# A change to a kernel

A Trainium2 kernel in Tile. Each change is traced through the code before it is run; then its result is given, and at the end why.

## The inputs

From the reference program:

~~~python
D_MODEL = 1024
BATCH = 1
SEQ = 512
DEPTH = 2
CHUNK = 64
Q_BLOCK = 128
PLE_DIM = 256
MLA_HEADS = 4
MLA_NOPE = 64
MLA_ROPE = 32
MLA_V = 64
MLA_Q_RANK = 192
MLA_KV_RANK = 128
ROPE_THETA = 10000.0
DIFF_HEADS = 4
DIFF_QK = 64
DIFF_V = 2 * DIFF_QK
SB_HEADS = 4
SB_D = 64
REL_BUCKETS = 32
REL_MAX_DIST = 128
N_EXPERTS = 16
N_GROUPS = 4
EXPERTS_PER_GROUP = N_EXPERTS // N_GROUPS
TOP_K = 2
D_EXPERT = 512
MLA_IN = MLA_Q_RANK + MLA_KV_RANK + MLA_ROPE
DIFF_IN = 2 * DIFF_HEADS * 2 * DIFF_QK + DIFF_HEADS * DIFF_V
SB_IN = 3 * SB_HEADS * SB_D
D_IN = MLA_IN + DIFF_IN + SB_IN
D_MIX = MLA_HEADS * MLA_V + DIFF_HEADS * DIFF_V + SB_HEADS * SB_D
DEEPNORM_ALPHA = (2 * DEPTH) ** 0.25
DEEPNORM_BETA = (8 * DEPTH) ** -0.25
EPS = 1e-5
NEG_INF = -1e30
kernel_name = "hybrid_chunk_causal_mla_diff_stickbreak_moe"
~~~

The reference program's inputs, by name, type and shape:

~~~text
x: float32 [1, 512, 1024]
p: float32 [2, 1, 512, 256]
positions: int32 [1, 512]
w_in: float32 [2, 1024, 2656]
mla_q_norm: float32 [2, 192]
mla_w_uq: float32 [2, 192, 384]
mla_kv_norm: float32 [2, 128]
mla_w_ukv: float32 [2, 128, 512]
diff_lambda_q1: float32 [2, 64]
diff_lambda_k1: float32 [2, 64]
diff_lambda_q2: float32 [2, 64]
diff_lambda_k2: float32 [2, 64]
diff_subln: float32 [2, 128]
rel_bias: float32 [32, 4]
w_o: float32 [2, 1024, 1024]
ln1_g: float32 [2, 1024]
ln1_b: float32 [2, 1024]
router_w: float32 [1024, 16]
router_b: float32 [16]
w_gate: float32 [2, 16, 1024, 512]
w_up: float32 [2, 16, 1024, 512]
w_down: float32 [2, 16, 512, 1024]
ple_proj: float32 [2, 256, 1024]
ple_gate: float32 [2, 1024, 1024]
ln2_g: float32 [2, 1024]
ln2_b: float32 [2, 1024]
~~~

## The kernel

This version passes the check below. Parts that the changes do not touch are left out, as marked.

~~~python
import math
from contextlib import ExitStack
from fractions import Fraction
import concourse.bass as bass
import concourse.tile as tile
from concourse import mybir
from concourse._compat import with_exitstack
F32 = mybir.dt.float32
F32R = mybir.dt.float32r
BF = mybir.dt.bfloat16
I32 = mybir.dt.int32
U32 = mybir.dt.uint32
AF = mybir.ActivationFunctionType
OP = mybir.AluOpType
AX = mybir.AxisListType
NEG = -1e30
EPS = 1e-5
L, S, D, NT = 2, 512, 1024, 4
NE, DE = 16, 512
ALPHA = (2 * L) ** 0.25
LINE = 640
CAP = 112
B_AT = (1152, 512, 768, 0)
STEPS = [(None, 15), (-90, 14), (-63, 13), (-45, 12), (-31, 11), (-22, 10), (-15, 9), (-11, 8), (-7, 7), (-6, 6),
         (-5, 5), (-4, 4), (-3, 3), (-2, 2), (-1, 1), (0, 0), (1, 17), (2, 18), (3, 19), (4, 20), (5, 21), (6, 22),
         (7, 23), (8, 24), (12, 25), (16, 26), (23, 27), (32, 28), (46, 29), (64, 30), (91, 31)]
C_ID, C_IOTA = 0, 128
C_COL = 256
# ... lines 29 to 31 left out
C_KEEP = C_T8 + 8
C_STRICT, C_CHUNK, C_TRI = C_KEEP, C_KEEP + 128, C_KEEP + 192
C_ALL = C_TRI + 128
# ... lines 35 to 55 left out
TWO_PI = 2 * Fraction("3.14159265358979323846264338327950288419716939937510582")
def parts(x):
    out = []
    for bits in (9, 21, 48):
        v = Fraction(round(x * 2 ** bits), 2 ** bits)
        out.append(float(v))
        x -= v
    return out
def residue(w):
    x = Fraction(2) ** w
    return x - round(x / TWO_PI) * TWO_PI
@with_exitstack
def tile_kernel(ctx, tc, A, out):
    nc = tc.nc
    V, SC, PE, G = nc.vector, nc.scalar, nc.tensor, nc.gpsimd
    f32 = lambda ap: ap.bitcast(F32)
    one = ctx.enter_context(tc.tile_pool(name="one", bufs=1))
    w2 = ctx.enter_context(tc.tile_pool(name="w2", bufs=5))
    w4 = ctx.enter_context(tc.tile_pool(name="w4", bufs=4))
    sm = ctx.enter_context(tc.tile_pool(name="sm", bufs=4))
    ps = ctx.enter_context(tc.tile_pool(name="ps", bufs=2, space=bass.MemoryType.PSUM))
    dr = ctx.enter_context(tc.tile_pool(name="dr", bufs=1, space=bass.MemoryType.DRAM))
    FLEX = (10, 13)
    MRING = [(4, 6), (14, 15), (5, 7)]
    TEMP = 11
    LAST = 8
    TPOS = 3
    SLOTS = [i for i in range(15) if i not in (*FLEX, TEMP, LAST)]
    RA = one.tile([128, len(SLOTS), 2048], F32R, name="RA")
    NRAW = 3
    RAW = one.tile([128, NRAW, 2048], F32, name="RAW")
    VB = one.tile([128, 4096], F32, name="VB")
    CT = one.tile([128, C_KEEP], F32, name="CT")
    IDB = one.tile([128, 128], BF, name="IDB")
    STB = one.tile([128, 128], BF, name="STB")
    CHB = one.tile([128, 64], BF, name="CHB")
    IOB = one.tile([128, 128], BF, name="IOB")
    TRB = one.tile([128, 128], BF, name="TRB")
    ONB = one.tile([128, 128], BF, name="ONB")
    ONF = one.tile([128, 128], F32, name="ONF")
    MLA_FIRST = (3, 2)
    MLA_REST = "a1 a0 n3 n2 n1 t3 l3 n0 t2 l2 t1 l1 t0 l0"
    LAST_RING = [(14, 12), (5, 7), (0, 2), (1, 3), (4, 6)]
    ON_POOL = (0,)
    HALF = one.tile([128, 8], F32, name="HALF")
    lnp = ctx.enter_context(tc.tile_pool(name="lnp", bufs=1))
    RW = one.tile([128, 8, 32], F32R, name="RW")
    RB = one.tile([128, 16], F32, name="RB")
    ID = CT[:, C_ID:C_ID + 128]
    col = lambda k: CT[:, k:k + 1]
    bias_d = dr.tile([4, 128, 1280], F32, name="bias_d")
    row_d = dr.tile([4, LINE], F32, name="row_d")
    line_d = dr.tile([4, 128, LINE], F32, name="line_d")
    tab_d = dr.tile([3, 16, 512], F32, name="tab_d")
    h1_d = [dr.tile([S, D], F32, name=f"h1_{i}") for i in range(L)]
    h2_d = [dr.tile([S, D], F32, name=f"h2_{i}") for i in range(L)]
    ov_d = [dr.tile([2, 4, NE, 128], I32, name=f"ov_{i}") for i in range(L)]
    over_d = dr.tile([S, D], F32, name="over_d")
    y_d = [dr.tile([S, D], F32, name=f"y_{i}") for i in range(L)]
    def acc(tag="mm"):
        return ps.tile([128, 512], F32, tag=tag, name=tag)
    def trp():
        return ps.tile([128, 4, 128], F32, tag="tr", name="trp")
    def after(later, earlier, wait=mybir.DependencyClass.NoSync):
        for e in earlier:
            tc.add_manual_dep(later.ins, e.ins.name, mybir.DependencyInfo(wait, mybir.DependencyReason.DATA),
                              reason="order")
    def R(slot, off, n, k=None):
        ap = (RA[:, SLOTS.index(slot)] if slot in SLOTS else state[f"slot{slot}"])[:, off:off + n]
        return ap.rearrange("p (k n) -> p k n", k=k) if k else ap
    def bc(src, n):
        return bass.AP(tensor=src.tensor, offset=src.offset, ap=[[0, 128], [1, n]])
    def column(src, n):
        return bass.AP(tensor=src.tensor, offset=src.offset, ap=[[1, n], [1, 1]])
# ... lines 130 to 132 left out
    def take(name, dtype, tag="LN"):
        state[name] = lnp.tile([128, 2048], dtype, name=name, tag=tag)
    state = {"ring": [0, 1, 2], "hold": [], "first": [], "copies": []}
    take("LN", F32)
    def raw_chunk(pieces, n):
        i = state["ring"].pop(0)
        state["ring"].append(i)
        t = (RAW[:, i] if i < NRAW else state[f"raw{i}"])[:, :n]
        for view, src in pieces:
            d = nc.sync.dma_start(view(t), src)
            state["last_load"] = d
            if state["hold"]:
                after(d, state["hold"], mybir.DependencyClass.Sync)
        return t
    def split(src, hi, lo, scale=None):
        if scale is None:
            return [SC.copy(hi, src), V.tensor_sub(lo, src, f32(hi))]
        return [SC.activation(hi, src, AF.Copy, scale=scale),
                V.scalar_tensor_tensor(lo, src, scale, f32(hi), op0=OP.mult, op1=OP.subtract)]
    def convert(raw, pair, n):
        hi, lo = R(pair[0], 0, n), R(pair[1], 0, n)
        for a in range(0, n, 1024):
            b = min(n, a + 1024)
            after(SC.copy(hi[:, a:b], raw[:, a:b]), state["copies"])
            after(V.tensor_sub(lo[:, a:b], raw[:, a:b], f32(hi[:, a:b])), state["first"])
        return hi, lo
    def chunk512(src, pair):
        hi, lo = convert(raw_chunk([(k512, src)], 2048), pair, 2048)
        return k512(hi), k512(lo)
    def mm3(o, sh, sl, mh, ml, start, stop):
        PE.matmul(o, sh, mh, start=start, stop=False)
        PE.matmul(o, sh, ml, start=False, stop=False)
        return PE.matmul(o, sl, mh, start=False, stop=stop)
    HS = (0, 1, 2, 3)
    def hT(part, k):
        return R(HS[2 * part + k // 4], (k % 4) * 512, 512)
    def rows_to_T(row, t, tags=("tr", "tr")):
        subs, his = [], []
        for g in range(2):
            p = acc(tags[g]).rearrange("p (j n) -> p j n", j=4)
            for j in range(4):
                PE.transpose(p[:, j], row[:, tsl(4 * g + j)], ID)
            hi, lo = [R(HS[2 * i + g], 0, 2048, 4)[:, :, tsl(t)] for i in range(2)]
            done = split(p, hi, lo)
            subs.append(done[1])
            his.append(done[0])
        return subs, his
    def base(t, a=0, b=1024):
        return VB[:, t * 1024 + a:t * 1024 + b]
    VD = VB[:, :2048].rearrange("p (t n) -> p t n", t=4)
    VS = VB[:, 2048:3072].rearrange("p (t n) -> p t n", t=4)
    VM = RAW[:, 2, 1024:].rearrange("p (t n) -> p t n", t=4)
    SC.dma_start(CT, A["consts"][:, :C_KEEP])
    masks = w4.tile([128, C_ALL - C_KEEP], F32, name="masks", tag="w4")
# ... lines 187 to 190 left out
    for t in range(NT):
# ... lines 192 to 194 left out
        d = nc.sync.dma_start(place(t), A["x"][0, tsl(t), :])
        after(d, loads[-1:] if t else [])
        loads.append(d)
        if t == 0:
            rows_to_T(place(t), t)
    V.tensor_copy(IDB, ID)
    V.tensor_copy(STB, masks[:, C_STRICT - C_KEEP:C_STRICT - C_KEEP + 128])
    V.tensor_copy(CHB, masks[:, C_CHUNK - C_KEEP:C_CHUNK - C_KEEP + 64])
# ... lines 203 to 207 left out
    W_IN = [A["w_in"][l].rearrange("(k p) c -> p k c", p=128) for l in range(L)]
    def first_chunks(l):
        raw = first_raw if l == 0 else raw_chunk([(k256, W_IN[l][:, :, 2400:2656])], 2048)
        hi, lo = convert(raw, (5, 7), 2048)
        return k256(hi), k256(lo)
    def value_chunks(l):
        return [chunk512(W_IN[l][:, 4 * i:4 * i + 4, 1376:1888], ((4, 6), (5, 7))[i]) for i in range(2)]
    def layer_params(l):
        q = G if l == 0 else nc.sync
        gq = sm.tile([128, 4], F32, name="gq", bufs=1)
        V.memset(gq, 0.0)
# ... lines 219 to 223 left out
        lv = w2.tile([128, 4, 64], F32, name="lv", tag="w2")
# ... lines 225 to 227 left out
        le = sm.tile([128, 2], F32, name="le", bufs=1)
# ... lines 229 to 231 left out
    MAGIC = 1.5 * 2.0 ** 23
    def nearest(o, x, unit):
        V.tensor_scalar(o, x, MAGIC * unit, None, op0=OP.add)
        V.tensor_scalar(o, o, -MAGIC * unit, None, op0=OP.add)
    def axpy(o, x, s, y):
        V.scalar_tensor_tensor(o, x, s, y, op0=OP.mult, op1=OP.add)
    def rotary_tables():
        p64 = w2.tile([128, 64], I32, name="p64", tag="w2")
        G.dma_start(p64, bass.AP(tensor=pos.tensor, offset=pos.offset, ap=[[0, 16], [64, 8], [1, 64]]))
        ag = w4.tile([128, 10, 64], F32, name="ag", tag="w4")
# ... lines 242 to 268 left out
        halfpi = sm.tile([128, 1], F32, name="halfpi", bufs=1)
# ... lines 270 to 277 left out
    def router_weights():
        rwr = w2.tile([128, 8, 16], F32, name="rwr", tag="w2")
        G.dma_start(rwr, A["router_w"].rearrange("(k p) e -> p k e", p=128))
        split(rwr, RW[:, :, :16], RW[:, :, 16:])
        G.dma_start(RB, bc(A["router_b"], 16))
    def bias_lines():
        relb = sm.tile([32, 4], F32, name="relb", bufs=1)
        G.dma_start(relb, A["rel_bias"])
        oneh = w4.tile([32, LINE], F32, name="oneh", tag="w4")
        G.dma_start(oneh, A["onehot"])
        ln = w4.tile([4, LINE], F32, name="ln", tag="w4")
# ... lines 289 to 296 left out
    def position_flag():
        prow = w2.tile([1, 512], I32, name="prow", tag="w2")
        G.dma_start(prow, bass.AP(tensor=pos.tensor, offset=pos.offset, ap=[[512, 1], [1, 512]]))
        it = w2.tile([1, 512], I32, name="it", tag="w2")
        G.iota(it, pattern=[[-1, 512]], base=0, channel_multiplier=0)
        after(V.tensor_tensor(it, it, prow, op=OP.add), state["first"])
        V.tensor_tensor(it, it, prow[:, 0:1].to_broadcast([1, 512]), op=OP.bitwise_xor)
        df = w2.tile([1, 512], F32, name="df", tag="w2")
        V.tensor_scalar(df, it, 0.0, None, op0=OP.not_equal)
        mxd = sm.tile([1, 1], F32, name="mxd", bufs=1)
        V.tensor_reduce(mxd, df, axis=AX.X, op=OP.max)
        flag = sm.tile([1, 1], I32, name="flag", bufs=1)
        V.tensor_copy(flag, mxd)
        return flag
    def relative_bias(flag):
# ... lines 312 to 320 left out
        with cond.Else():
# ... lines 322 to 337 left out
            for qb in range(4):
# ... lines 339 to 342 left out
                for h in range(4):
                    for t, b in STEPS:
                        data = rbc[:, b, h:h + 1].to_broadcast([128, n])
                        if t is None:
                            V.tensor_copy(bt[:, :n], data)
                        else:
                            V.tensor_scalar(rel[:, 1, :n], rel[:, 0, :n], float(t), None, op0=OP.is_ge)
                            V.copy_predicated(bt[:, :n], rel[:, 1, :n].bitcast(U32), data)
                    nc.sync.dma_start(bias_d[h, :, B_AT[qb]:B_AT[qb] + n], bt[:, :n])
    for l in range(L):
# ... lines 353 to 357 left out
        def project_vd():
            vd = value_chunks(l)
            for t in range(NT):
                p = acc()
                for k in range(8):
                    w = vd[k // 4]
                    mm3(p, hT(0, k)[:, tsl(t)], hT(1, k)[:, tsl(t)], w[0][:, k % 4], w[1][:, k % 4], k == 0, k == 7)
                SC.copy(VD[:, t], p)
        def project_vs():
            for t in range(NT):
                p = acc()
                for k in range(8):
                    if l == 0 and k == 4 and t + 1 < NT:
                        state["first"], state["copies"] = rows_to_T(place(t + 1), t + 1)
                    mm3(p[:, :256], hT(0, k)[:, tsl(t)], hT(1, k)[:, tsl(t)], vs[0][:, k], vs[1][:, k], k == 0, k == 7)
                SC.copy(VS[:, t], p[:, :256])
        ring = [(4, 6), (5, 7)]
        def turn(ring=ring):
            ring.append(ring.pop(0))
            return ring[-1]
        def in_chunk(ranges, pair=None):
            n = sum(b - a for a, b in ranges)
            pieces, o = [], 0
            for a, b in ranges:
                pieces.append((lambda t, o=o, m=b - a: t.rearrange("p (k c) -> p k c", k=8)[:, :, o:o + m],
                               W_IN[l][:, :, a:b]))
                o += b - a
            hi, lo = convert(raw_chunk(pieces, 8 * n), pair or turn(), 8 * n)
            return (hi.rearrange("p (k c) -> p k c", k=8), lo.rearrange("p (k c) -> p k c", k=8))
        def proj_T(w, c0):
            p = acc()
            for k in range(8):
                mm3(p, w[0][:, k, c0:c0 + 128], w[1][:, k, c0:c0 + 128], hT(0, k), hT(1, k), k == 0, k == 7)
            return p
        def proj_qk(q0, k0, qslot, kslot, ko, pair=None):
            w = in_chunk([(q0, q0 + 128), (k0, k0 + 128)], pair)
            kl = R(qslot, 1024, 512)
            pq, heads = proj_T(w, 0), []
            for o in range(2):
                rows, others = slice(64 * o, 64 * o + 64), slice(64 - 64 * o, 128 - 64 * o)
                q, k = R(qslot, 512 * o, 512), R(kslot, ko + 512 * o, 512)
                split(pq[rows], q[rows], q[others], 0.125)
                heads.append((q, k, kl, rows, others))
            pk = proj_T(w, 128)
            for q, k, kl, rows, others in heads:
                split(pk[rows], k[rows], kl[rows])
                G.tensor_copy(k[others], f32(k[rows]))
            return heads
        def scores_packed(head, qb):
            q, k, kl, rows, others = head
            s = acc("s")
            n = max(256, 128 * (qb + 1))
            PE.matmul(s[:, :n], q[:, tsl(qb)], k[:, :n], start=True, stop=False)
            PE.matmul(s[:, :n], q[rows, tsl(qb)], kl[rows, :n], start=False, stop=False)
            return s
        def scores(qh, ql, kh, kl, qb, rows):
            s = acc("s")
            n = max(256, 128 * (qb + 1))
            mm3(s[:, :n], qh[:rows, tsl(qb)], ql[:rows, tsl(qb)], kh[:rows, :n], kl[:rows, :n], True, False)
            return s
        def to_PT(P, n, eng):
            p = trp()
            for kb in range(n // 128):
                PE.transpose(p[:, kb], P[:, tsl(kb)], ID)
            pt = w2.tile([128, 512], F32, name="pt", tag="w2")
            src = p.rearrange("p a b -> p (a b)")[:, :n]
            (SC.copy if eng is SC else V.tensor_copy)(pt[:, :n], src)
            return pt
        MIX = [[R(s, o + 512 * i, 512) for i in range(2)]
               for s, o in ((14, 0), (14, 1024), (11, 0), (11, 1024), (9, 0), (9, 1024), (8, 0), (8, 1024))]
        sig, exps = [], []
        def attend_sb(j, heads):
            av = acc("av")
            for qb in range(4):
                n = 128 * (qb + 1)
                pts = []
                for o in range(2):
                    s = scores_packed(heads[o], qb)
                    PE.matmul(s[:, n - 128:n], IDB, STB, start=False, stop=True)
                    E = w4.tile([128, 2, 512], F32, name="E", tag="w4")
                    sig.append(SC.activation(E[:, 1, :n], s[:, :n], AF.Sigmoid, scale=-1.0))
                    sig.append(SC.activation(E[:, 0, :n], s[:, :n], AF.Sigmoid))
                    pr = w2.tile([128, 512], F32, name="pr", tag="w2")
                    rev = E[:, 1, 1:n][:, ::-1]
                    V.tensor_tensor_scan(pr[:, :n - 1][:, ::-1], rev, rev, 1.0, OP.mult, OP.bypass)
                    V.tensor_tensor(E[:, 0, :n - 1], E[:, 0, :n - 1], pr[:, :n - 1], op=OP.mult)
                    pts.append(to_PT(E[:, 0], n, SC))
                for kb in range(qb + 1):
                    for o in range(2):
                        PE.matmul(av[64 * o:64 * o + 64, tsl(qb)], VS[:, kb, (2 * j + o) * 64:(2 * j + o + 1) * 64],
                                  pts[o][:, tsl(kb)], start=kb == 0, stop=kb == qb)
            split(av, MIX[6 + j][0], MIX[6 + j][1])
        nlam = sm.tile([128, 1], F32, name="nlam", bufs=1)
        def attend_diff(h, heads):
            op_ = acc("av").rearrange("p (a b) -> p a b", a=4)
            rz4 = sm.tile([128, 4], F32, name="rz4")
            ss = sm.tile([128, 4], F32, name="ss")
            bias = []
            if h % 2 == 0:
                LN = state["LN"]
                nc.sync.dma_start(LN[:, :1280], bias_d[h])
                bias = [LN[:, B_AT[qb]:B_AT[qb] + 128 * qb + 128] for qb in range(4)]
            else:
                bt = w2.tile([128, 512], F32, name="bt", tag="w2")
                LN = state["LN"]
                nc.sync.dma_start(LN[:, 1280:], bias_d[h, :, :768])
                nc.sync.dma_start(bt, bias_d[h, :, 768:])
                bias = [bt[:, 384:], LN[:, 1792:], bt[:, :384], LN[:, 1280:1792]]
            for qb in range(4):
                n = 128 * (qb + 1)
                E = w4.tile([128, 2, 512], F32, name="E", tag="w4")
                mx = sm.tile([128, 2], F32, name="mx2")
                z = sm.tile([128, 2], F32, name="z2")
                for m in range(2):
                    s = scores_packed(heads[m], qb)
                    PE.matmul(s[:, n - 64:n], IDB, CHB, start=False, stop=True)
                    V.tensor_tensor_reduce(E[:, m, :n], s[:, :n], bias[qb], scale=1.0, scalar=-3.0e38,
                                           op0=OP.add, op1=OP.max, accum_out=mx[:, m:m + 1])
                    nb = sm.tile([128, 1], F32, name="nb2")
                    V.tensor_scalar(nb, mx[:, m:m + 1], -1.0, None, op0=OP.mult)
                    exps.append(SC.activation(E[:, m, :n], E[:, m, :n], AF.Exp, bias=nb, accum_out=z[:, m:m + 1]))
                rz2 = sm.tile([128, 1], F32, name="rz2")
                V.reciprocal(rz2, z[:, 1:2])
                V.reciprocal(rz4[:, qb:qb + 1], z[:, 0:1])
                c = sm.tile([128, 1], F32, name="c")
                V.scalar_tensor_tensor(c, z[:, 0:1], nlam, rz2, op0=OP.mult, op1=OP.mult)
                V.scalar_tensor_tensor(E[:, 0, :n], E[:, 1, :n], c, E[:, 0, :n], op0=OP.mult, op1=OP.add)
                pt = to_PT(E[:, 0], n, SC)
                for kb in range(qb + 1):
                    PE.matmul(op_[:, qb], pt[:, tsl(kb)], VD[:, kb, tsl(h)], start=kb == 0, stop=kb == qb)
            on = w2.tile([128, 4, 128], F32, name="on", tag="w2")
            for qb in range(4):
                SC.activation(on[:, qb], op_[:, qb], AF.Square, scale=rz4[:, qb:qb + 1], accum_out=ss[:, qb:qb + 1])
            vs_ = sm.tile([128, 4], F32, name="vs")
            V.tensor_scalar(vs_, ss, 1.0 / 128, EPS, op0=OP.mult, op1=OP.add)
            fs = sm.tile([128, 4], F32, name="fs")
            G.tensor_tensor(fs, vs_, HALF[:, :4], op=OP.pow)
            V.scalar_tensor_tensor(fs, fs, 1.0 - lam_init, rz4, op0=OP.mult, op1=OP.mult)
            for qb in range(4):
                V.tensor_scalar(on[:, qb], op_[:, qb], fs[:, qb:qb + 1], None, op0=OP.mult)
            def finish(later=[]):
                p = trp()
                for qb in range(4):
                    after(PE.transpose(p[:, qb], on[:, qb], ID), later)
                split(p.rearrange("p a b -> p (a b)"), MIX[2 + h][0], MIX[2 + h][1], gq[:, 3:4])
            return finish
        MQK = [[R(h, 512 * i, 512) for i in range(4)] for h in range(4)]
        cq = [[R(13, 512 * (2 * i + j), 512) for j in range(2)] for i in range(2)]
        ck = [R(10, 512 * j, 512) for j in range(2)]
        qr_hl = [R(10, 1024 + 512 * j, 512) for j in range(2)]
        SWAP = [(i + 16) % 32 for i in range(32)]
        rsq = sm.tile([128, 2, 4], F32, name="rsq", bufs=1)
        m2 = lambda ap: ap.rearrange("p h n -> p (h n)")
        def project_mla():
            wm = in_chunk([(0, 192), (288, 352)])
            wk = in_chunk([(192, 320)])
            pa1 = proj_T(wm, 0)
            split(pa1, cq[0][0], cq[0][1], gq[:, 0:1])
            sq = RAW[:, 2, 1024:].rearrange("p (a n) -> p a n", a=2)
            SC.activation(sq[:, 0], pa1, AF.Square)
            pa2 = proj_T(wm, 128)
            pb = proj_T(wk, 0)
            split(pa2, cq[1][0], cq[1][1], gq[:, 1:2])
            SC.activation(sq[:64, 1], pa2[:64], AF.Square)
            ROPE = RAW[:, 2, :1024].rearrange("p (a n) -> p a n", a=2)
            nc.sync.dma_start(ROPE[:, 0], bass.AP(tensor=tab_d.tensor, offset=tab_d.offset,
                                            ap=[[0, 8], [512, 16], [1, 512]]))
            nc.sync.dma_start(ROPE[:, 1], bass.AP(tensor=tab_d.tensor, offset=tab_d.offset + 8192,
                                            ap=[[0, 4], [8192, 2], [512, 16], [1, 512]]))
            kr = w4.tile([128, 2, 512], F32, name="kr", tag="w4")
            V.stream_shuffle(kr[64:96, 0], pa2[96:128], SWAP)
            V.tensor_tensor(kr[64:96, 1], pa2[96:128], ROPE[96:128, 0], op=OP.mult)
            V.tensor_tensor(kr[64:96, 0], kr[64:96, 0], ROPE[64:96, 1], op=OP.mult)
            V.tensor_add(kr[64:96, 0], kr[64:96, 0], kr[64:96, 1])
            split(kr[64:96, 0], MQK[0][2][64:96], MQK[0][3][64:96])
            for h in range(1, 4):
                G.dma_start(R(h, 1024, 1024)[64:96], R(0, 1024, 1024)[64:96])
            ckg = w2.tile([128, 512], F32, name="ckg", tag="w2")
            SC.activation(ckg, pb, AF.Copy, scale=gq[:, 2:3])
            sqk = w2.tile([128, 512], F32, name="sqk", tag="w2")
            SC.activation(sqk, pb, AF.Square)
            stp = acc("s")
            for t in range(NT):
                PE.matmul(stp[:, 4 + t:5 + t], sqk[:, tsl(t)], ONF[:, :1], start=True, stop=True)
            for t in range(NT):
                PE.matmul(stp[:, t:t + 1], sq[:, 0, tsl(t)], ONF[:, :1], start=True, stop=False)
                PE.matmul(stp[:, t:t + 1], sq[:64, 1, tsl(t)], ONF[:64, :1], start=False, stop=True)
            nv = sm.tile([128, 8], F32, name="nv", bufs=1)
            V.tensor_scalar(nv[:, :4], stp[:, :4], 1.0 / 192, EPS, op0=OP.mult, op1=OP.add)
            V.tensor_scalar(nv[:, 4:], stp[:, 4:8], 1.0 / 128, EPS, op0=OP.mult, op1=OP.add)
            nr = sm.tile([128, 8], F32, name="nr", bufs=1)
            G.tensor_tensor(nr, nv, HALF, op=OP.pow)
            V.tensor_scalar(rsq[:, 0], nr[:, :4], 96 ** -0.5, None, op0=OP.mult)
            V.tensor_scalar(rsq[:, 1], nr[:, :4], -(96 ** -0.5), None, op0=OP.mult)
            dg = w2.tile([128, 4, 128], F32, name="dg", tag="w2")
            for t in range(NT):
                V.tensor_scalar(dg[:, t], ID, nr[:, 4 + t:5 + t], None, op0=OP.mult)
            prb = acc("s")
            PE.matmul(prb, ONF, dg.rearrange("p t n -> p (t n)"), start=True, stop=True)
            V.tensor_tensor(ckg, ckg, prb, op=OP.mult)
            split(ckg, ck[0], ck[1])
            return ROPE
        def up_mla(ROPE):
            uq, ukv = A["mla_w_uq"][l], A["mla_w_ukv"][l]
            raw = raw_chunk([(lambda t: t[:, 0:384], uq[0:128]), (lambda t: t[:64, 384:768], uq[128:192]),
                             (lambda t: t[64:, 384:768], uq[0:64]), (lambda t: t[:, 768:1280], ukv)], 1280)
            UN, UR, UKV = [], [], []
            for s_ in turn():
                u = R(s_, 0, 1280)
                UN.append(u[:, 0:512].rearrange("p (k h n) -> p k h n", k=2, h=4))
                UR.append(u[:, 512:768].rearrange("p (k h n) -> p k h n", k=2, h=4))
                UKV.append(u[:, 768:1280].rearrange("p (s h n) -> p s h n", s=2, h=4))
            rq = raw[:, :768].rearrange("p (k h n) -> p k h n", k=2, h=4)
            for kt in range(2):
                split(rq[:, kt, :, 64:96], UR[0][:, kt], UR[1][:, kt])
                split(rq[:, kt, :, 0:64], UN[0][:, kt], UN[1][:, kt])
            rk = raw[:, 768:].rearrange("p (h s n) -> p s h n", s=2, h=4)
            for i in range(2):
                split(rk[:, i], UKV[0][:, i], UKV[1][:, i])
            p = acc()
            for kt in range(2):
                mm3(p, m2(UR[0][:, kt]), m2(UR[1][:, kt]), cq[kt][0], cq[kt][1], kt == 0, kt == 1)
            qs = RAW[:, 2, 1024:].rearrange("p (a n) -> p a n", a=2)
            V.stream_shuffle(qs[:, 0], p, SWAP)
            V.tensor_tensor(qs[:, 1], p, ROPE[:, 0], op=OP.mult)
            V.tensor_tensor(qs[:, 0], qs[:, 0], ROPE[:, 1], op=OP.mult)
            V.tensor_add(qs[:, 0], qs[:, 0], qs[:, 1])
            split(qs[:, 0], qr_hl[0], qr_hl[1])
            for h in range(4):
                G.dma_start(R(h, 0, 1024)[64:96], R(10, 1024, 1024)[32 * h:32 * h + 32])
            return UN, UKV
        def up_rest(UN, UKV):
            for j in range(2):
                p = acc()
                for kt in range(2):
                    mm3(p, m2(UN[0][:, kt, 2 * j:2 * j + 2]), m2(UN[1][:, kt, 2 * j:2 * j + 2]),
                        cq[kt][0], cq[kt][1], kt == 0, kt == 1)
                for o in range(2):
                    split(p[64 * o:64 * o + 64], MQK[2 * j + o][0][:64], MQK[2 * j + o][1][:64])
            for j in range(2):
                p = acc()
                mm3(p, m2(UKV[0][:, 0, 2 * j:2 * j + 2]), m2(UKV[1][:, 0, 2 * j:2 * j + 2]), ck[0], ck[1], True, True)
                for o in range(2):
                    split(p[64 * o:64 * o + 64], MQK[2 * j + o][2][:64], MQK[2 * j + o][3][:64])
            for t in range(NT):
                p = acc()
                mm3(p[:, :256], ck[0][:, tsl(t)], ck[1][:, tsl(t)], m2(UKV[0][:, 1]), m2(UKV[1][:, 1]), True, True)
                SC.copy(VM[:, t], p[:, :256])
        def attend_mla(qb):
            n = 128 * (qb + 1)
            av = acc("av").rearrange("p (j n) -> p j n", j=4)
            for j in range(2):
                pts = []
                for o in range(2):
                    h = 2 * j + o
                    s = scores(*MQK[h], qb, rows=96)
                    PE.matmul(s[:, n - 64:n], IDB, CHB, start=False, stop=True)
                    mx = sm.tile([128, 1], F32, name="mx")
                    V.tensor_reduce(mx, s[:, :n], axis=AX.X, op=OP.max)
                    nb = sm.tile([128, 1], F32, name="nb")
                    V.tensor_tensor(nb, mx, rsq[:, 1, qb:qb + 1], op=OP.mult)
                    P = w2.tile([128, 512], F32, name="P", tag="w2")
                    z = sm.tile([128, 1], F32, name="z")
                    exps.append(SC.activation(P[:, :n], s[:, :n], AF.Exp, bias=nb, scale=rsq[:, 0, qb:qb + 1],
                                              accum_out=z))
                    rz = sm.tile([128, 1], F32, name="rz")
                    V.reciprocal(rz, z)
                    V.tensor_scalar(P[:, :n], P[:, :n], rz, None, op0=OP.mult)
                    pts.append(to_PT(P, n, SC if o else V))
                for kb in range(qb + 1):
                    for o in range(2):
                        PE.matmul(av[64 * o:64 * o + 64, j], VM[:, kb, (2 * j + o) * 64:(2 * j + o + 1) * 64],
                                  pts[o][:, tsl(kb)], start=kb == 0, stop=kb == qb)
            for j in range(2):
                split(av[:, j], MIX[j][0][:, tsl(qb)], MIX[j][1][:, tsl(qb)])
        SBQ = lambda j, *a: proj_qk(1888 + 128 * j, 2144 + 128 * j, *a)
        DQ = lambda h, *a: proj_qk(352 + 128 * h, 864 + 128 * h, *a)
        def relative():
            if l > 0:
                return
            relative_bias(flag)
        def zero_sums():
            if l > 0:
                return
            zero = w4.tile([128, 1024], F32, name="zero", tag="w4")
            G.memset(zero, 0.0)
            for i in range(L):
                for t in range(NT):
                    nc.sync.dma_start(y_d[i][tsl(t), :], zero)
        project_vs()
        if l == 0:
            flag = position_flag()
            bias_lines()
            params = layer_params(0)
            rotary_tables()
        sb = [SBQ(0, 8, 9, 0, (11, 14))]
        sb.append(SBQ(1, 12, 9, 1024, (10, 13)))
        state["copies"] = []
        relative()
        attend_sb(0, sb[0])
        project_vd()
        attend_sb(1, sb[1])
        gq, le = params
        dq = [DQ(0, 11, 10, 0, (13, 14))]
        state["hold"], state["first"] = [], []
        lam = SC.activation(le, le, AF.Exp)
        after(lam, sig)
        V.scalar_tensor_tensor(nlam, le[:, 1:2], -lam_init, le[:, 0:1], op0=OP.add, op1=OP.subtract)
        dq.append(DQ(1, 13, 10, 1024))
        finish = attend_diff(0, dq[0])
        if l == 0:
            router_weights()
        dq.append(DQ(2, 9, 14, 0))
        finish()
        finish = attend_diff(1, dq[1])
        zero_sums()
        dq.append(DQ(3, 12, 14, 1024))
        finish()
        w_o = A["w_o"][l].rearrange("(k p) c -> p k c", p=128)
        h_src = A["x"][0] if l == 0 else h2_d[l - 1]
        def w_o_chunk(ks, half, pair):
            pieces = [(lambda v, i=i: k512(v)[:, i:i + 2], w_o[:, ks[i]:ks[i] + 2, half * 512:(half + 1) * 512])
                      for i in (0, 2)]
            hi, lo = convert(raw_chunk(pieces, 2048), pair, 2048)
            return {k: (k512(hi)[:, i], k512(lo)[:, i]) for i, k in enumerate(ks)}
        def project_o(WO, half, t, ks, scale, total=None):
            p = acc()
            for k in ks:
                mm3(p, MIX[k][0][:, tsl(t)], MIX[k][1][:, tsl(t)], WO[k][0], WO[k][1], k == ks[0], k == ks[-1])
            b = base(t, 512 * half, 512 * half + 512)
            if total is None:
                V.scalar_tensor_tensor(b, b, scale, p, op0=OP.mult, op1=OP.add)
            else:
                V.tensor_tensor_reduce(b, p, b, scale=scale, scalar=0.0, op0=OP.add, op1=OP.add, accum_out=total)
        EARLY, LATE = (6, 7, 2, 3), (4, 5, 0, 1)
        ORDER = "2mrE3u"
        later = None
        wop, WO = [], []
        todo = [(half, t) for half in range(2) for t in (3, 2, 0, 1)]
        def next_weights():
            WO.append(w_o_chunk(EARLY, len(WO), wop[len(WO)]))
        finish = None
        for c in ORDER:
            if c == "m":
                ROPE = project_mla()
                wop.append(ring[-1])
            elif c == "r":
                ups = up_mla(ROPE)
                wop.append(ring[-1])
            elif c == "u":
                up_rest(*ups)
            elif c == "E":
                next_weights()
                for t in (3, 2):
                    nc.sync.dma_start(base(t), h_src[tsl(t), :])
                for i in range(2):
                    half, t = todo.pop(0)
                    project_o(WO[half], half, t, EARLY, ALPHA)
            else:
                later = attend_diff(int(c), dq[int(c)])
            if finish:
                finish()
            finish, later = later, None
        nc.sync.dma_start(state["LN"][:, :1024], bc(A["ln1_g"][l], 1024))
        nc.sync.dma_start(state["LN"][:, 1024:], bc(A["ln1_b"][l], 1024))
        next_weights()
        for t in (0, 1):
            nc.sync.dma_start(base(t), h_src[tsl(t), :])
        for t in MLA_FIRST:
            attend_mla(t)
        for half, t in todo:
            project_o(WO[half], half, t, EARLY, ALPHA)
        WO = [w_o_chunk(LATE, half, ((4, 6), (10, 13))[half]) for half in range(2)]
        mring = MRING[:]
        prow_ = w4.tile([128, 4, 256], F32, name="prow_", tag="w4")
        nc.sync.dma_start(prow_, A["p"][l, 0].rearrange("(t p) d -> p t d", p=128))
        pT = [[R(12, 512 * (2 * i + kd), 512) for kd in range(2)] for i in range(2)]
        for kd in range(2):
            p = trp()
            for t in range(NT):
                PE.transpose(p[:, t], prow_[:, t, tsl(kd)], ID)
            split(p.rearrange("p a b -> p (a b)"), pT[0][kd], pT[1][kd], 0.5)
        wg = A["ple_gate"][l].rearrange("(k p) c -> p k c", p=128)
        wp = A["ple_proj"][l].rearrange("(k p) c -> p k c", p=128)
        def proj_weights(q):
            pr_ = w2.tile([128, 512], F32, name="pr_", tag="w2")
            nc.sync.dma_start(k256(pr_), wp[:, :, q * 256:(q + 1) * 256])
            pj = w4.tile([128, 2, 512], F32R, name="pj", tag="w4")
            split(pr_, pj[:, 0], pj[:, 1])
            return [k256(pj[:, i]) for i in range(2)]
        def gate_weights(q, pair):
            src = wg[:, :, q * 256:(q + 1) * 256]
            return [k256(x) for x in convert(raw_chunk([(k256, src)], 2048), pair, 2048)]
        def embed(q, t, g0, pj):
            p = acc("s" if q or t < 2 else "mm")
            for k in range(8):
                mm3(p[:, :256], hT(0, k)[:, tsl(t)], hT(1, k)[:, tsl(t)], g0[0][:, k], g0[1][:, k], k == 0, k == 7)
            for kd in range(2):
                mm3(p[:, 256:], pT[0][kd][:, tsl(t)], pT[1][kd][:, tsl(t)], pj[0][:, kd], pj[1][:, kd],
                    kd == 0, kd == 1)
            th = w2.tile([128, 512], F32, name="th", tag="w2")
            SC.activation(th[:, :256], p[:, :256], AF.Tanh, scale=0.5)
            prod = V.scalar_tensor_tensor(th[:, :256], th[:, :256], 1.0, p[:, 256:], op0=OP.add, op1=OP.mult)
            if q == 0 and t >= 2:
                after(prod, [ohs_made])
            b = base(t, 256 * q, 256 * q + 256)
            V.scalar_tensor_tensor(b, b, ALPHA, th[:, :256], op0=OP.mult, op1=OP.add)
        pows, squares = {}, {}
        LN = state["LN"]
        def first_norm(t):
            row = base(t)
            sums = sm.tile([128, 3], F32, name="sums")
            for half in range(2):
                project_o(WO[half], half, t, LATE, 1.0, sums[:, half:half + 1])
            nm = sm.tile([128, 1], F32, name="nm")
            V.tensor_scalar(nm, sums[:, 0:1], sums[:, 1:2], -1.0 / 1024, op0=OP.add, op1=OP.mult)
            sq = RAW[:, 2, :1024]
            squares[t] = SC.activation(sq, row, AF.Square, bias=nm, accum_out=sums[:, 2:3])
            z = w4.tile([128, 1024], F32, name="z", tag="w4")
            V.scalar_tensor_tensor(z, row, nm, LN[:, :1024], op0=OP.add, op1=OP.mult)
            ve = sm.tile([128, 1], F32, name="ve")
            V.tensor_scalar(ve, sums[:, 2:3], 1.0 / 1024, EPS, op0=OP.mult, op1=OP.add)
            rs = sm.tile([128, 1], F32, name="rs")
# ... lines 781 to 786 left out
        def logits(t):
            for k in range(8):
                PE.matmul(plg[:, t, :32], hT(0, k)[:, tsl(t)], RW[:, k], start=k == 0, stop=False)
                PE.matmul(plg[:, t, :16], hT(1, k)[:, tsl(t)], RW[:, k, :16], start=False, stop=k == 7)
        plg = None
        for c in MLA_REST.split():
            t = int(c[1])
            if c[0] == "a":
                attend_mla(t)
# ... lines 796 to 803 left out
        for e in exps:
            after(e, [lam])
        state["ring"] = [0, 1, 2]
        ew0 = gate_weights(0, (5, 7)), proj_weights(0)
        T4 = lambda n, dt=F32: sm.tile([128, 4, 16], dt, name=n, bufs=1)
        T8 = lambda n, dt=F32: sm.tile([128, 2, 4, 16], dt, name=n, bufs=1)
        sco = T4("sco")
        lgs = sm.tile([128, 4, 32], F32, name="lgs", bufs=1)
# ... lines 812 to 819 left out
        pr = w2.tile([128, 16, 6], F32, name="pr6", tag="w2")
# ... lines 821 to 824 left out
        grs = sm.tile([128, 4, 4], F32, name="grs", bufs=1)
        V.tensor_reduce(grs.rearrange("p t g -> p (t g)"), pr, axis=AX.X, op=OP.max)
        fm = sm.tile([128, 4], F32, name="fm")
        V.tensor_reduce(fm, grs, axis=AX.X, op=OP.max)
        key = sm.tile([128, 4, 4], F32, name="key", bufs=2)
        V.tensor_tensor(key, grs, fm[:, :, None].to_broadcast([128, 4, 4]), op=OP.is_equal)
        V.tensor_tensor(key, key, CT[:, None, C_W4:C_W4 + 4].to_broadcast([128, 4, 4]), op=OP.mult)
        fm = sm.tile([128, 4], F32, name="fm")
# ... lines 833 to 839 left out
        top = sm.tile([128, 4, 8], F32, name="top", bufs=1)
        tix = sm.tile([128, 4, 8], U32, name="tix", bufs=1)
# ... lines 842 to 845 left out
        tif = sm.tile([128, 2, 4], F32, name="tif", bufs=1)
# ... lines 847 to 861 left out
        B = sm.tile([128, 2, 4, 80], BF, name="B", bufs=1)
# ... lines 863 to 865 left out
        rank = sm.tile([128, 8], F32, name="rank", bufs=1)
# ... lines 867 to 869 left out
        def slot_tables(j, name):
            pv = acc("av")
            ohs = w2.tile([128, 8, 128], BF, name="ohs", tag="w2")
            for i in range(8):
                made = V.tensor_scalar(ohs[:, i], IOB, float(CAP + 128 * (j - 1) if j else 0), rank[:, i:i + 1],
                                       op0=OP.add, op1=OP.is_equal)
                for m in range(2):
                    PE.matmul(pv[:, :16], ohs[:, i], c8(B)[:, i, 16 * m:16 * m + 16], start=i + m == 0, stop=i + m == 8)
            ti = sm.tile([128, 16], I32, name=f"ti{name}", bufs=1)
# ... lines 879 to 883 left out
            vv = sm.tile([128, 48], F32, name="vv", bufs=1)
            SC.copy(vv, pv[:, 32:80])
            gs = sm.tile([128, 16], F32, name=f"gs{name}", bufs=1)
# ... lines 887 to 889 left out
        def gate_parts(made):
            after(V.tensor_tensor(tmp, oh, sco[:, None].to_broadcast([128, 2, 4, 16]), op=OP.mult), [made])
            gate = sm.tile([128, 2, 4], F32, name="gate", bufs=1)
            g8 = gate.rearrange("p c t -> p (c t)")
            V.tensor_reduce(g8, c8(tmp), axis=AX.X, op=OP.add)
            den = sm.tile([128, 4], F32, name="den", bufs=1)
# ... lines 896 to 898 left out
            for i in range(3):
                gb = sm.tile([128, 8], BF, name="gb", bufs=2)
# ... lines 901 to 908 left out
        cmx = sm.tile([128, 1], F32, name="cmx", bufs=1)
        V.tensor_reduce(cmx, prk[:, 64:80], axis=AX.X, op=OP.max)
        cmi = sm.tile([128, 1], I32, name="cmi", bufs=1)
        V.tensor_copy(cmi, cmx)
        def gather(dst, idx):
            G.indirect_dma_start(out=dst, out_offset=None, in_=h1_d[l],
                                 in_offset=bass.IndirectOffsetOnAxis(ap=idx.bitcast(U32), axis=0),
                                 bounds_check=S - 1, oob_is_err=False)
        def scatter(src, idx, dst):
            G.indirect_dma_start(out=dst, out_offset=bass.IndirectOffsetOnAxis(ap=idx.bitcast(U32), axis=0),
                                 in_=src, in_offset=None, bounds_check=S - 1, oob_is_err=False, compute_op=OP.add)
# ... lines 920 to 922 left out
        def load_tokens(e):
            xg = w4.tile([128, 1024], F32, name="xg", tag="w4")[:CAP]
            G.memset(xg, 0.0)
            gather(xg, ti[:CAP, e:e + 1])
            xh, xl = [R(8 + e % 2, o, 8 * CAP, 8) for o in (0, 1024)]
            for g in range(2):
                p = trp()
                for jj in range(4):
                    PE.transpose(p[:, jj, :CAP], xg[:, tsl(4 * g + jj)], ID[:CAP, :CAP])
                split(p[:, :, :CAP], xh[:, 4 * g:4 * g + 4], xl[:, 4 * g:4 * g + 4])
            return xh, xl
        def expert_chunk(w, e, i):
            src = wdn[e, :, :, i * 512:(i + 1) * 512] if w == "d" else {"g": wgt, "u": wup}[w][e, :, 4 * i:4 * i + 4]
            return chunk512(src, turn(mring))
        def first_matmul(w, e, xs, between=None):
            p = acc(("mm", "av")[e % 2])[:CAP]
            for i in range(2):
                if (e, w) == (0, "g"):
                    state["first"], state["copies"] = [pows[0]], [his[-1] if i else squares[0]]
                if (e, w, i) == (0, "u", 1):
                    state["first"] = [ohs_made]
                hi, lo = expert_chunk(w, e, i)
                state["first"], state["copies"] = [], []
                for kk_ in range(4):
                    k = 4 * i + kk_
                    made = mm3(p, xs[0][:, k], xs[1][:, k], hi[:, kk_], lo[:, kk_], k == 0, k == 7)
                    if between and k == BETWEEN:
                        between([made])
            return p
        def overflow():
            most = nc.values_load(cmi[0:1, 0:1], min_val=0, max_val=S)
            with tc.If(most > CAP):
# ... lines 955 to 958 left out
                zero = w4.tile([128, 1024], F32, name="zero", tag="w4")
# ... lines 960 to 962 left out
                W = RAW[:, state["ring"][0]].rearrange("p (k c) -> p k c", k=4)
                with tc.For_i(0, NE, 1) as e:
                    for j in range(4):
                        idx = []
                        for i in range(2):
                            ix = sm.tile([128, 1], I32, name=f"ix{i}")
                            nc.sync.dma_start(ix, ov_d[l][i, j, bass.ds(e, 1), :].rearrange("e s -> s e"))
                            idx.append(ix)
                        xg = w4.tile([128, 1024], F32, name="xg", tag="w4")
                        G.memset(xg, 0.0)
                        gather(xg, idx[0])
                        xt = w4.tile([128, 8, 128], F32, name="xt", tag="w4")
                        for g in range(2):
                            p = trp()
                            for jj in range(4):
                                PE.transpose(p[:, jj], xg[:, tsl(4 * g + jj)], ID)
                            SC.copy(xt[:, 4 * g:4 * g + 4], p)
                        pgu = []
# ... lines 981 to 988 left out
                        sg = w2.tile([128, 512], F32, name="sg", tag="w2")
# ... lines 990 to 992 left out
                        for kd in range(4):
                            PE.transpose(p[:, kd], sg[:, tsl(kd)], ID)
                        ht = w2.tile([128, 4, 128], F32, name="ht", tag="w2")
                        SC.copy(ht, p)
                        yt = w4.tile([128, 1024], F32, name="yt", tag="w4")
# ... lines 998 to 1013 left out
        BETWEEN = 3
        EMBEDS = {2: 1, 6: 2, 10: 3}
        xs = load_tokens(0)
        pg = first_matmul("g", 0, xs)
        for e in range(NE):
            sg = w2.tile([128, 512], F32, name="sg", tag="w2")[:CAP]
            SC.activation(sg, pg, AF.Silu)
            xn = load_tokens(e + 1) if e + 1 < NE else None
            pu = first_matmul("u", e, xs)
            V.tensor_tensor(sg, sg, pu, op=OP.mult)
            turned = []
            def turn_hidden(earlier):
                for i in range(2):
                    x = w2.tile([128, 512], F32R, name=f"ht{i}", tag="w2")[:, :4 * CAP]
                    turned.append(x.rearrange("p (k n) -> p k n", k=4))
                p = trp()
                for kd in range(4):
                    after(PE.transpose(p[:, kd, :CAP], sg[:, tsl(kd)], ID[:CAP, :CAP]), earlier)
                return split(p[:, :, :CAP], *turned)
            def ln2_weights():
                take("LN", F32)
                for i, nme in enumerate(("ln2_g", "ln2_b")):
                    d = nc.sync.dma_start(state["LN"][:, 1024 * i:1024 * i + 1024], bc(A[nme][l], 1024))
                    after(d, [state["last_load"]])
                    after(d, [y_in[2]], mybir.DependencyClass.Sync)
            def down(half, p):
                hi, lo = expert_chunk("d", e, half)
                for kd in range(4):
                    mm3(p, turned[0][:, kd], turned[1][:, kd], hi[:, kd], lo[:, kd], kd == 0, kd == 3)
                return p
            def weigh(p, half):
                SC.activation(yt[:, half * 512:(half + 1) * 512], p, AF.Copy, scale=gs[:CAP, e:e + 1])
# ... lines 1046 to 1063 left out
            else:
# ... lines 1065 to 1073 left out
                yt = w4.tile([128, 1024], F32, name="yt", tag="w4")[:CAP]
# ... lines 1075 to 1078 left out
            if e == NE - 2:
                if l + 1 < L:
                    params = layer_params(l + 1)
                tok = sm.tile([128, 1], F32, name="tok", bufs=1)
                V.tensor_copy(tok, ti[:, NE - 1:])
        LN = state["LN"]
        chain = {}
        def norm_sums(t):
            row = w4.tile([128, 1024], F32, name="row", tag="w4")
            sums = sm.tile([128, 3], F32, name="sums")
# ... lines 1089 to 1094 left out
            nm = sm.tile([128, 1], F32, name="nm")
# ... lines 1096 to 1098 left out
        def norm_scale(t, row, sums, nm):
            chain["z", t] = V.scalar_tensor_tensor(row, row, nm, LN[:, :1024], op0=OP.add, op1=OP.mult)
            ve = sm.tile([128, 1], F32, name="ve")
            chain["v", t] = V.tensor_scalar(ve, sums[:, 2:3], 1.0 / 1024, EPS, op0=OP.mult, op1=OP.add)
            rs = sm.tile([128, 1], F32, name="rs")
            chain["p", t] = G.tensor_tensor(rs, ve, HALF[:, 0:1], op=OP.pow)
            return rs
        def norm_out(t, row, rs):
            if t in ON_POOL:
                for i in range(2):
                    c = slice(512 * i, 512 * i + 512)
                    SC.activation(row[:, c], row[:, c], AF.Copy, scale=rs)
                    G.tensor_tensor(row[:, c], row[:, c], LN[:, 1024 + c.start:1024 + c.stop], op=OP.add)
            else:
                chain["f", t] = V.scalar_tensor_tensor(row, row, rs, LN[:, 1024:], op0=OP.mult, op1=OP.add)
            if l + 1 < L:
                nc.sync.dma_start(h2_d[l][tsl(t), :], row)
                rows_to_T(row, t)
            else:
                nc.sync.dma_start(out[0, tsl(t), :], row)
        at = {}
# ... lines 1120 to 1133 left out
        for a, b in zip(order, order[1:]):
            after(chain[b], [chain[a]])
        state["first"] = [chain["f", 3]]
        state["hold"] = y_in
_INS = ['x', 'p', 'positions', 'w_in', 'mla_q_norm', 'mla_w_uq', 'mla_kv_norm', 'mla_w_ukv',
# ... lines 1139 to 1141 left out
def kernel(**inputs):
# ... lines 1143 to 1149 left out
    for name, a in named.items():
        arrays[f"in_{name}_dram"] = a
        args[name] = nc.dram_tensor(f"in_{name}_dram", a.shape, mybir.dt.from_np(a.dtype), kind="ExternalInput").ap()
    res = nc.dram_tensor("out_0_dram", (1, S, D), F32, kind="ExternalOutput").ap()
# ... lines 1154 to 1158 left out
~~~

## The check

Each version is built for the chip and then run in the instruction-level simulator with its race detector on. The run must end, and the outputs must be finite and agree with the reference within bounds. A version can fail by a data race, a semaphore race, a deadlock, NaN or inf, wrong values, a read of memory that it has not written, or a refusal by the build. The simulator fills memory that was never written with NaN and refuses most reads of bytes that still belong to an earlier tile. Tile gives a tile its slot at its first write; tiles of one tag take their slots in the order in which the code first writes them, while other ready work may be reordered; a deadlock over slots is found when the kernel is built.

## Change 1, to the kernel above

~~~diff
--- before.py
+++ after.py
@@ -448,7 +448,7 @@
                                   pts[o][:, tsl(kb)], start=kb == 0, stop=kb == qb)
             split(av, MIX[6 + j][0], MIX[6 + j][1])
         nlam = sm.tile([128, 1], F32, name="nlam", bufs=1)
-        def attend_diff(h, heads):
+        def attend_diff(h, heads, pending=None):
             op_ = acc("av").rearrange("p (a b) -> p a b", a=4)
             rz4 = sm.tile([128, 4], F32, name="rz4")
             ss = sm.tile([128, 4], F32, name="ss")
@@ -464,6 +464,8 @@
                 nc.sync.dma_start(bt, bias_d[h, :, 768:])
                 bias = [bt[:, 384:], LN[:, 1792:], bt[:, :384], LN[:, 1280:1792]]
             for qb in range(4):
+                if qb == 2 and pending:
+                    pending()
                 n = 128 * (qb + 1)
                 E = w4.tile([128, 2, 512], F32, name="E", tag="w4")
                 mx = sm.tile([128, 2], F32, name="mx2")
@@ -495,10 +497,10 @@
             V.scalar_tensor_tensor(fs, fs, 1.0 - lam_init, rz4, op0=OP.mult, op1=OP.mult)
             for qb in range(4):
                 V.tensor_scalar(on[:, qb], op_[:, qb], fs[:, qb:qb + 1], None, op0=OP.mult)
-            def finish(later=[]):
+            def finish():
                 p = trp()
                 for qb in range(4):
-                    after(PE.transpose(p[:, qb], on[:, qb], ID), later)
+                    PE.transpose(p[:, qb], on[:, qb], ID)
                 split(p.rearrange("p a b -> p (a b)"), MIX[2 + h][0], MIX[2 + h][1], gq[:, 3:4])
             return finish
         MQK = [[R(h, 512 * i, 512) for i in range(4)] for h in range(4)]
@@ -536,6 +538,8 @@
             SC.activation(ckg, pb, AF.Copy, scale=gq[:, 2:3])
             sqk = w2.tile([128, 512], F32, name="sqk", tag="w2")
             SC.activation(sqk, pb, AF.Square)
+            return ROPE, (sq, sqk, ckg)
+        def latent_norm(sq, sqk, ckg):
             stp = acc("s")
             for t in range(NT):
                 PE.matmul(stp[:, 4 + t:5 + t], sqk[:, tsl(t)], ONF[:, :1], start=True, stop=True)
@@ -556,7 +560,6 @@
             PE.matmul(prb, ONF, dg.rearrange("p t n -> p (t n)"), start=True, stop=True)
             V.tensor_tensor(ckg, ckg, prb, op=OP.mult)
             split(ckg, ck[0], ck[1])
-            return ROPE
         def up_mla(ROPE):
             uq, ukv = A["mla_w_uq"][l], A["mla_w_ukv"][l]
             raw = raw_chunk([(lambda t: t[:, 0:384], uq[0:128]), (lambda t: t[:64, 384:768], uq[128:192]),
@@ -668,11 +671,9 @@
         if l == 0:
             router_weights()
         dq.append(DQ(2, 9, 14, 0))
-        finish()
-        finish = attend_diff(1, dq[1])
+        finish = attend_diff(1, dq[1], finish)
         zero_sums()
         dq.append(DQ(3, 12, 14, 1024))
-        finish()
         w_o = A["w_o"][l].rearrange("(k p) c -> p k c", p=128)
         h_src = A["x"][0] if l == 0 else h2_d[l - 1]
         def w_o_chunk(ks, half, pair):
@@ -691,18 +692,18 @@
                 V.tensor_tensor_reduce(b, p, b, scale=scale, scalar=0.0, op0=OP.add, op1=OP.add, accum_out=total)
         EARLY, LATE = (6, 7, 2, 3), (4, 5, 0, 1)
         ORDER = "2mrE3u"
-        later = None
         wop, WO = [], []
         todo = [(half, t) for half in range(2) for t in (3, 2, 0, 1)]
         def next_weights():
             WO.append(w_o_chunk(EARLY, len(WO), wop[len(WO)]))
-        finish = None
         for c in ORDER:
             if c == "m":
-                ROPE = project_mla()
+                ROPE, stats = project_mla()
                 wop.append(ring[-1])
+                finish()
             elif c == "r":
                 ups = up_mla(ROPE)
+                latent_norm(*stats)
                 wop.append(ring[-1])
             elif c == "u":
                 up_rest(*ups)
@@ -714,10 +715,7 @@
                     half, t = todo.pop(0)
                     project_o(WO[half], half, t, EARLY, ALPHA)
             else:
-                later = attend_diff(int(c), dq[int(c)])
-            if finish:
-                finish()
-            finish, later = later, None
+                finish = attend_diff(int(c), dq[int(c)], finish if c == "2" else None)
         nc.sync.dma_start(state["LN"][:, :1024], bc(A["ln1_g"][l], 1024))
         nc.sync.dma_start(state["LN"][:, 1024:], bc(A["ln1_b"][l], 1024))
         next_weights()
@@ -725,6 +723,9 @@
             nc.sync.dma_start(base(t), h_src[tsl(t), :])
         for t in MLA_FIRST:
             attend_mla(t)
+            if finish:
+                finish()
+            finish = None
         for half, t in todo:
             project_o(WO[half], half, t, EARLY, ALPHA)
         WO = [w_o_chunk(LATE, half, ((4, 6), (10, 13))[half]) for half in range(2)]
~~~

### Trace

1. The diff, hunk by hunk.
 - `attend_diff(h, heads, pending=None)`: a new parameter.
 - `if qb == 2 and pending: pending()`: runs an earlier head's `finish` in mid-head. It touches PSUM tag `tr`, the w2 tile `on` and a `MIX` slot.
 - `finish()` loses its `later` argument, which defaulted to an empty list.
 - `project_mla` now ends after `sqk` and returns `ROPE, (sq, sqk, ckg)`.
 - `latent_norm(sq, sqk, ckg)` takes over the `stp` matmuls (PSUM tag `s`), `nv`, `nr`, `rsq`, `dg` (w2), `prb` and the split into `ck`.
 - Heads 0 and 1: `finish` is passed into the next head.
 - The `ORDER` loop: `finish()` after `project_mla` in "m". "r" runs `up_mla(ROPE)`, then `latent_norm(*stats)`. Heads "2" and "3" assign `finish`.
 - After the loop, `finish` runs once behind the first `attend_mla`.

2. Which `finish` runs where? `finish = attend_diff(0, dq[0])` is passed to head 1 and runs there at `qb == 2`. Head 1's closure is passed to head 2 through `finish if c == "2" else None`. Head 2's closure runs in "m". Head 3 gets None, so its closure survives to the `MLA_FIRST = (3, 2)` loop, runs after `attend_mla(3)` and is set to None. Each of the four runs exactly once, and each closes over its own `on` and `h`.

3. Does a later `finish` overwrite operands still in use? `MIX[2]` and `MIX[3]` are slot 11 at 0 and 1024. Slot 11 held the q and kl of head 0, whose scores come earlier in the code. `MIX[4]` is slot 9 at 0, the q of head 2, written after head 2. `MIX[5]` is slot 9 at 1024..2047, which overlaps head 2's kl at 1024..1535, also finished. Consumers: EARLY `(6, 7, 2, 3)` is first used at "E", after finishes 0 and 1. LATE `(4, 5, 0, 1)` is used in `first_norm`, after finish 3. The order `finish` then consumer holds for all four.

4. Can the w2 tag, with 5 slots, lock up?
 - Head 1: `on0`, `rwr` (l = 0 only), `bt`, `pt`, `pt`, then finish 0 frees `on0`. `rwr` is freed by its split, so `pt`, `pt`, `on1` follow.
 - Head 2: `on1`, `pt`, `pt`, finish 1, `pt`, `pt`, `on2`.
 - "m": `on2`, `ckg`, `sqk`, then finish 2. "r" adds `dg`.
 - `attend_mla(3)`: `on3`, `P`, `pt`, `P`, `pt` make five. The first `P` is released by its transposes before the next pair's `P` is written.
 No tile waits for a slot whose release comes behind it in the code.

5. PSUM: tags `mm`, `tr`, `s` and `av` with two buffers each fill eight banks, as declared. `trp()` in the pending call takes a `tr` bank between the uses in `to_PT`, and each such bank is evacuated by a copy before a third is needed. `stp` now takes an `s` bank after `up_mla`, whose only accumulator is `mm`. Within `stp`, the columns 4 to 7 are single matmuls, and each column t is a start followed at once by its second half. The `first_mm` clearing that the Trainium skill describes for a bank x quadrant therefore breaks no open sum.

6. The moved block reads three buffers: `sqk` and `ckg` are w2 tiles held until `latent_norm`. The third is not a pool tile of its own: `sq = RAW[:, 2, 1024:].rearrange("p (a n) -> p a n", a=2)`, which is columns 1024..2047 of RAW row 2. Its contents are `SC.activation(sq[:, 0], pa1, AF.Square)` and `SC.activation(sq[:64, 1], pa2[:64], AF.Square)`.
 Does anything between "m" and the call in "r" write those bytes?

7. `up_mla` runs first in "r". It has `qs = RAW[:, 2, 1024:].rearrange("p (a n) -> p a n", a=2)`: the same RAW row, the same columns, the same shape [128, 2, 512]. It writes `V.stream_shuffle(qs[:, 0], p, SWAP)`, then `V.tensor_tensor(qs[:, 1], p, ROPE[:, 0], op=OP.mult)`, then the product and the sum into `qs[:, 0]`. So `sq[:, 0]` and `sq[:, 1]` are fully overwritten before `latent_norm` is called. In the old order the `stp` matmuls preceded `up_mla`.

8. Does Tile see it as a hazard? The dependencies follow code order on the RAW tile. The `qs` writes wait for the Square writes, and the `stp` matmuls wait for the `qs` writes. Everything is ordered, and the bytes belong to the same tile and have been written. Neither a race nor a stale-tile read is raised; the matmuls deterministically read the rotary queries.

9. Numbers: for t = 0, `stp[:, 0:1]` becomes the sum over 128 partitions of `qs[:, 0, 0:128]` plus the sum over 64 partitions of `qs[:, 1, 0:128]`. For t = 3 the columns are 384..511. Formerly these were sums of squares. Now they are signed values: q rotated, and q times the first rotary table. Nothing makes such a sum non-negative. Over 4 x 128 tokens and two layers, many negative sums are to be expected.

10. `nv[:, :4]` is `stp / 192 + EPS`, with EPS = 1e-5 too small to restore the sign. Then `G.tensor_tensor(nr, nv, HALF, op=OP.pow)`. The fill of `HALF` is in a part left out, but each use, for instance `rs` from variance plus EPS, makes it an inverse square root. A negative base under a power of minus one half is NaN.
 `rsq[:, 0]` and `rsq[:, 1]` carry it as `scale` and through `nb` as `bias` of the Exp in `attend_mla`. It then goes to `z`, `P`, `av`, `MIX[0]` and `MIX[1]`, and through `project_o` into the row.

11. The other half of `latent_norm`: `stp[:, 4:8]` comes from `sqk`, an untouched w2 tile, so `ck` is right. `up_rest` reads `ck` only in "u", after "r". `qr_hl` at slot 10, 1024.. and `ck` at slot 10, 0..1023 are disjoint. `wop.append(ring[-1])` is unaffected, since `latent_norm` makes no `turn()`.

12. Weighing: slots, banks, closures and operand legality trace clean, so the build and its slot search should succeed and no race is in sight. The certain fault, on every schedule, is the overwritten `sq`. Its first visible form is expected to be NaN from the power of negative sums in layer 0. Finite wrong values would be the outcome only if every sum happened to be positive or the power ignored the sign.

Verdict before the run: it produces NaN or inf (chance of passing: 2 in 100).

### Result

The version produced NaN or inf.

~~~text
NonfiniteError: nr_2866 has 256 nan elements, 50%
~~~

## Trying a fix

Step 7 found the overwrite and step 10 the power. `nr_2866` is an instance of `nr`; 256 NaN at 50% means 512 values, the size of `nr[:, :4]`, whose bases come from the overwritten `sq`. Giving `qs` its own w4 tile keeps the new order.

~~~diff
--- before.py
+++ after.py
@@ -581,5 +581,5 @@
             for kt in range(2):
                 mm3(p, m2(UR[0][:, kt]), m2(UR[1][:, kt]), cq[kt][0], cq[kt][1], kt == 0, kt == 1)
-            qs = RAW[:, 2, 1024:].rearrange("p (a n) -> p a n", a=2)
+            qs = w4.tile([128, 2, 512], F32, name="qs", tag="w4")
             V.stream_shuffle(qs[:, 0], p, SWAP)
             V.tensor_tensor(qs[:, 1], p, ROPE[:, 0], op=OP.mult)
~~~

The squares now stay in RAW row 2 until the `stp` matmuls, and `VM` is written only later in `up_rest`. The new tile has 1024 fp32 values per partition, the size of `E`, so w4 does not grow. Its four slots suffice: `kr` and earlier `E` tiles end before it, and `qs` ends at its split. The remaining risk is a fault in the moved `finish` calls that the NaN hid; their slots and banks recount clean. Chance of passing: 90 in 100.

The patched version passed the check.

The pass confirms that separate bytes for `qs` remove the NaN and that no second fault was hidden behind it in this check; the patched version was not run on a chip. The try also took for granted that the `raw_chunk` load in `up_mla` does not land in RAW row 2; the printed lines do not show how `state["ring"]` stands there. Such a load would overwrite columns 0 to 1279, with part of the squares and all of `ROPE`, and the passes before and after the change fit its absence. The patch cures the fault and keeps the whole change, at the price of one w4 slot during `up_mla`. Calling `latent_norm(*stats)` before `up_mla(ROPE)` would also mend it, but gives up the new order.

## Why change 1 failed

The deciding rule is Tile's, not the chip's: accesses to the same bytes of one tile, at least one of them a write, keep program order, so a view returns the last value written before the read, whichever name wrote it. Before change 1 the `stp` matmuls stood inside `project_mla`, ahead of `up_mla`, and that order alone protected the squares. A chip would be harmed too (not run), since the statistics are wrong data in any case.

The trace in hindsight. Steps 6 and 7 decided it, by finding `sq` and `qs` on the same RAW columns with the read moved behind the overwrite; steps 9 and 10 hold as well. The result settles step 12's doubt between NaN and finite wrong values. Step 10 rested on the fill of `HALF`, a left-out line, inferred from its other uses; the message fits that inference. Step 8's ordered, race-free overwrite agrees with the reported error, which is not a race. The pass of the patched version bears out the slot, bank and closure counts of steps 2 to 5.

To carry over. When a consumer is split off and called later, check for every value handed across whether it is its own tile or a view of a shared buffer, and whether any code now in between writes the same columns.
